# A change to a kernel

A Trainium2 kernel in Tile. Each change is traced through the code before it is run; then its result is given, and at the end why.

## The inputs

From the reference program:

~~~python
D_MODEL = 2048
BATCH = 1
SEQ = 512
DEPTH = 1
DEC_BATCH = 1
DEC_SEQ = 64
PAST_LEN = 256
CHUNK = 64
D_MIX = D_MODEL
D_RWKV = D_MIX // 2
D_S5 = D_MIX - D_RWKV
HEAD_SIZE = 64
N_HEADS = D_RWKV // HEAD_SIZE
DECAY_LORA = 64
AAA_LORA = 64
GATE_LORA = 160
N_SHIFT = 3 * D_RWKV + DECAY_LORA + AAA_LORA + GATE_LORA
N_IN = N_SHIFT + D_S5
S5_GROUP = 16
S5_GROUPS = D_S5 // S5_GROUP
S5_STATE = 64
D_FF = -(-8 * D_MODEL // (3 * 256)) * 256
ALPHA = (2 * DEPTH) ** 0.25
BETA = (8 * DEPTH) ** -0.25
LN_EPS = 1e-5
GN_EPS = 64e-5
kernel_name = 'rwkv7_s5_hymba_streaming_step'
_first_inputs = setup_inputs
~~~

The reference program's inputs, by name, type and shape:

~~~text
x_prompt: float32 [1, 512, 2048]
x_sample: float32 [1, 64, 2048]
cache_shift: float32 [1, 1, 1, 3360]
state_wkv: float32 [1, 1, 16, 64, 64]
state_s5_re: float32 [1, 1, 64, 64]
state_s5_im: float32 [1, 1, 64, 64]
ln_in_g: float32 [2048]
ln_in_b: float32 [2048]
w_in: float32 [1, 2048, 4384]
mu_shift: float32 [1, 3360]
w0: float32 [1, 1024]
w_lora_up: float32 [1, 64, 1024]
a0: float32 [1, 1024]
a_lora_up: float32 [1, 64, 1024]
g_lora_up: float32 [1, 160, 1024]
k_k: float32 [1, 1024]
k_a: float32 [1, 1024]
r_k: float32 [1, 16, 64]
gn_g: float32 [1, 1024]
gn_b: float32 [1, 1024]
s5_a_re: float32 [1, 64, 64]
s5_a_im: float32 [1, 64, 64]
s5_log_dt: float32 [1, 64]
s5_b_re: float32 [1, 64, 64, 16]
s5_b_im: float32 [1, 64, 64, 16]
s5_c_re: float32 [1, 64, 16, 64]
s5_c_im: float32 [1, 64, 16, 64]
s5_d: float32 [1, 64, 16]
glu_w: float32 [1, 1024, 1024]
glu_b: float32 [1, 1024]
w_out: float32 [1, 2048, 2048]
ln1_g: float32 [1, 2048]
ln1_b: float32 [1, 2048]
ffn_w1: float32 [1, 2048, 5632]
ffn_w3: float32 [1, 2048, 5632]
ffn_w2: float32 [1, 5632, 2048]
ln2_g: float32 [1, 2048]
ln2_b: float32 [1, 2048]
~~~

## The kernel

This version passes the check below. Parts that the changes do not touch are left out, as marked.

~~~python
import math
from contextlib import ExitStack
import concourse.bass as bass
import concourse.tile as tile
from concourse import mybir
from concourse._compat import with_exitstack
F32 = mybir.dt.float32
F32R = mybir.dt.float32r
I32 = mybir.dt.int32
AF = mybir.ActivationFunctionType
ALU = mybir.AluOpType
AX = mybir.AxisListType
PSUM = bass.MemoryType.PSUM
DRAM = bass.MemoryType.DRAM
P = 128
D = 2048
KT = 16
NT = 576
HF = 288
NCH = 9
C = 64
NSH = 3360
DFF = 5632
NG = 72
ALPHA = 2.0 ** 0.25
GN_EPS = 64e-5
LN_EPS = 1e-5
DEC = math.exp(-0.5)
_CONSTS = {}
# ... lines 30 to 46 left out
HC = C // 2
NCONST = 3 * P + HC + 3 * C + 2
@with_exitstack
def tile_hybrid_step(ctx: ExitStack, tc: tile.TileContext, a, o, dbg=None):
    nc = tc.nc
    dbg = dbg or {}
    V = nc.vector
    S = nc.scalar
    T = nc.tensor
    G = nc.gpsimd
    cst = ctx.enter_context(tc.tile_pool(name="cst", bufs=1))
    drp = ctx.enter_context(tc.tile_pool(name="drp", bufs=1, space=DRAM))
    big = ctx.enter_context(tc.tile_pool(name="big", bufs=4))
    wraw = ctx.enter_context(tc.tile_pool(name="wraw", bufs=3))
    wsp = ctx.enter_context(tc.tile_pool(name="wsp", bufs=3))
    tp2 = ctx.enter_context(tc.tile_pool(name="tp2", bufs=3))
    cons = cst.tile([P, NCONST], F32, name="cons")
# ... lines 64 to 70 left out
    def dump(name, ap):
        if name in dbg:
            nc.sync.dma_start(dbg[name], ap)
    def dump_at(name, ap, *idx):
        if name in dbg:
            nc.sync.dma_start(dbg[name][idx], ap)
    def bc(ap, n):
        return ap.unsqueeze(len(ap.shape)).broadcast_to([*ap.shape, n])
    def bcm(ap, n):
        return ap.unsqueeze(1).broadcast_to([ap.shape[0], n, *ap.shape[1:]])
    def h2(ap):
        return ap.rearrange("p (a b) -> p a b", a=2)
    def tt(out, x, y, op):
        V.tensor_tensor(out, x, y, op)
    def stt(out, x, s, y, op0, op1):
        V.scalar_tensor_tensor(out, x, s, y, op0, op1)
    def rsqrt(pool, xe, eps=None):
        shp = list(xe.shape)
        if eps is not None:
            x, xe = xe, pool.tile(shp, F32, tag="rs_x", name="rs_x")
            V.tensor_scalar(xe, x, eps, None, ALU.add)
        y = pool.tile(shp, F32, tag="rs_y", name="rs_y")
        t1 = pool.tile(shp, F32, tag="rs_t", name="rs_t")
# ... lines 94 to 102 left out
    def mm(out, w, x, **kw):
        T.matmul(out, w, x, **kw)
        m, n = w.shape[-1], x.free_size() if hasattr(x, "free_size") else math.prod(x.shape[1:])
        if w.dtype == F32R:
            Clock.t += max(n / 2.4 + 3, m * 0.81)
        else:
            Clock.t += 2 * max(n / 1.2 + 3, m * 0.83, 27) * (1 if m == P else 0.75)
    def tr(out, x, i_):
        T.transpose(out, x, i_)
        Clock.t += max(x.shape[-1], x.shape[0]) * 0.85
    def flip(out, in_, q):
        mm(out, in_, ident[q, q], start=True, stop=True, skip_group_check=True)
# ... lines 115 to 118 left out
    pd = psA.enter_context(tc.tile_pool(name="pd", bufs=2, space=PSUM))
    psr = psA.enter_context(tc.tile_pool(name="psr", bufs=1, space=PSUM))
    def small(tag):
        return psr.tile([P, 512], F32, tag=tag, name=tag)
    def t2_(nm):
        return tp2.tile([P, NT], F32, tag="t", name=nm)
    def flat(name):
        ap = a[name]
        pat = {1: "n -> n", 2: "o n -> (o n)", 3: "o n k -> (o n k)", 4: "o p q n -> (o p q n)"}[len(ap.shape)]
        return ap if len(ap.shape) == 1 else ap.rearrange(pat)
    real = {"mu": "mu_shift", "cache": "cache_shift", "s5_d": "s5_d"}
    def load_vecs(group, gi, pool):
        n = sum(k for _, k in group)
        nat = pool.tile([n, P], F32, name=f"nat{gi}")
        r0 = 0
# ... lines 134 to 143 left out
        pv = cst.tile([P, n], F32, name=f"pv{gi}")
        V.tensor_copy(pv, pt[:, :n])
        r0 = 0
# ... lines 147 to 149 left out
    xh = [big.tile([P, 8, NT], F32R, tag="big", name=f"xh{i}") for i in range(2)]
    xl = [big.tile([P, 8, NT], F32R, tag="big", name=f"xl{i}") for i in range(2)]
    x0d = drp.tile([D, NT], F32, name="x0d")
    od = drp.tile([D // 2, NT], F32, name="od")
    ud = drp.tile([D // 2, 8, NG], F32, name="ud")
    yd = drp.tile([D // 2, 8, NG], F32, name="yd")
    zd = drp.tile([D // 2, NT], F32, name="zd")
    rtd = [drp.tile([P, 32, NG], F32, name=f"rtd{i}") for i in range(2)]
    rkd = drp.tile([D // 2 * 3, NT], F32, name="rkd")
    bvd = drp.tile([D // 2, NT], F32, name="bvd")
    lwd = drp.tile([3, D // 2, NT], F32, name="lwd")
    md = [drp.tile([2, NCH, C, C], F32, name=f"md{i}") for i in range(2)]
    td = [drp.tile([2, NCH, C, C], F32, name=f"td{i}") for i in range(2)]
    kd = drp.tile([D // 2, 8, P], F32, name="kd")
    rk = ExitStack()
    rc = rk.enter_context(tc.tile_pool(name="rc", bufs=1))
    shp = rk.enter_context(tc.tile_pool(name="shp", bufs=1))
    pbp = rk.enter_context(tc.tile_pool(name="pbp", bufs=1))
    lrx = ExitStack()
    lr = lrx.enter_context(tc.tile_pool(name="lr", bufs=1, side="right"))
    with tc.tile_pool(name="lnp", bufs=1) as lnp, tc.tile_pool(name="lns", bufs=2) as lns, \
            tc.tile_pool(name="lnx", bufs=16) as lnx:
        xs = []
        toks = [(a["x_prompt"][0, 128 * i:128 * i + 128, :], 128) for i in range(4)] + [(a["x_sample"][0], 64)]
        for i, (src, n) in enumerate(toks):
            xt = lnp.tile([n, D], F32, name=f"xt{i}")
# ... lines 176 to 180 left out
        mv = lns.tile([P, 5, 2], F32, name="mv")
        V.memset(mv[:, 4, :], 1.0)
        def moments(i):
            xt, n = xs[i]
            st = lns.tile([n, 4, 6], F32, name="st")
            for q in range(4):
                V.bn_stats(st[:, q, :], xt[:, 512 * q:512 * q + 512])
            V.bn_aggr(mv[:n, i, :], st)
        def scale(i0, i1):
            rs = rsqrt(lns, mv[:, i0:i1, 1], LN_EPS)
            nb = lns.tile([P, i1 - i0], F32, name="nb")
            stt(nb, mv[:, i0:i1, 0], -1.0, rs, ALU.mult, ALU.mult)
            for i in range(i0, i1):
                (xt, n), j = xs[i], i - i0
                if i:
                    V.tensor_scalar(xt, xt, mv[:n, i, 0:1], rs[:n, j:j + 1], ALU.subtract, ALU.mult)
                else:
                    S.activation(xt, xt, AF.Identity, bias=nb[:n, j:j + 1], scale=rs[:n, j:j + 1])
        late = []
        def turn_in(k, i0, i1):
# ... lines 201 to 205 left out
            x = lnx.tile([P, 320], F32, tag="x", name="x")[:, :t1 - t0]
# ... lines 207 to 231 left out
    dp = cst.tile([P, 80], F32, name="dp")
# ... lines 233 to 244 left out
    def load4(src):
        raw = wraw.tile([P, 512], F32, tag="raw", name="raw")
        nc.sync.dma_start(raw.rearrange("p (k c) -> p k c", c=P), src.rearrange("(k p) c -> p k c", p=P))
        wh = wsp.tile([P, 512], F32R, tag="wh", name="wh")
        wl = wsp.tile([P, 512], F32R, tag="wl", name="wl")
        S.copy(wh, raw)
        tt(wl, raw, wh.bitcast(F32), ALU.subtract)
        return [(wh[:, P * k:P * k + P], wl[:, P * k:P * k + P]) for k in range(4)]
    def gmm3(ps, ws, xhk, xlk, first, last):
        for h in range(2):
            n = 0
            for w, xh_, xl_ in zip(ws, xhk, xlk):
                for wp_, xp in ((w[0], xh_), (w[0], xl_), (w[1], xh_)):
                    mm(ps[h], wp_, xp[:, h * HF:(h + 1) * HF], start=first and n == 0, stop=last and n == 11)
                    n += 1
                    if n % 4 == 0:
                        yield 0
    def halves(tag="pb"):
        return [pd.tile([P, 512], F32, tag=tag, name=tag)[:, :HF] for _ in range(2)]
    def gproj(src, col, xhs, xls):
        ps = halves()
        n4 = 2 * len(xhs)
        for q in range(n4):
            with tc.high_priority(offset=Clock.lead):
                ws = load4(src[q * 512:(q + 1) * 512, col:col + P])
            yield from gmm3(ps, ws, [xhs[q // 2][:, (q % 2) * 4 + k, :] for k in range(4)],
                            [xls[q // 2][:, (q % 2) * 4 + k, :] for k in range(4)], q == 0, q == n4 - 1)
        return ps
    def run(g):
        while True:
            try:
                next(g)
            except StopIteration as e:
                return e.value
    def proj(*args):
        return run(gproj(*args))
    def projs(srcs, xhs, xls):
        ps = [halves() for _ in srcs]
        n4 = 2 * len(xhs)
        for q in range(n4):
            for (src, col), p_ in zip(srcs, ps):
                with tc.high_priority(offset=Clock.lead):
                    ws = load4(src[q * 512:(q + 1) * 512, col:col + P])
                run(gmm3(p_, ws, [xhs[q // 2][:, (q % 2) * 4 + k, :] for k in range(4)],
                         [xls[q // 2][:, (q % 2) * 4 + k, :] for k in range(4)], q == 0, q == n4 - 1))
        return ps
    def hs(ap):
        return [ap[:, :HF], ap[:, HF:NT]]
    w_in = a["w_in"][0]
    nsh = rc.tile([P, 2, 27], F32, name="nsh")
    def gshifted(col, i):
        ps = yield from gproj(w_in, col, xh, xl)
        pb = pbp.tile([P, NT + 1], F32, tag="pbuf", name="pbuf")
        V.memset(pb[:, 0:1], 0.0)
        for d_, p_ in zip(hs(pb[:, 1:]), ps):
            S.copy(d_, p_)
        out = shp.tile([P, NT], F32, tag="psh", name="psh")
# ... lines 302 to 304 left out
        fix = pbp.tile([P, 1], F32, tag="fix", name="fix")
# ... lines 306 to 309 left out
    def shifted(*args):
        return run(gshifted(*args))
    def u_tile(bt):
        ps = proj(w_in, NSH + bt * P, xh, xl)
        ut = t2_("ut").rearrange("p (j n) -> p j n", j=8)
        for h in range(2):
            S.copy(ut[:, ::-1, 36 * h:36 * h + 36].rearrange("p j n -> p n j"),
                   ps[h].rearrange("p (n j) -> p n j", j=8))
        nc.sync.dma_start(ud[bt * P:(bt + 1) * P], ut)
# ... lines 319 to 321 left out
    s5c = s5x.enter_context(tc.tile_pool(name="s5c", bufs=1))
    s5p = s5x.enter_context(tc.tile_pool(name="s5p", bufs=8))
    rtp = ExitStack()
    rtb = rtp.enter_context(tc.tile_pool(name="rtb", bufs=1))
    def t5_(nm):
        return s5p.tile([P, NT], F32, tag="t5", name=nm)
    if True:
        M = 32
        natre = rtb.tile([32, 7, P], F32, name="natre")
        for i, nm in enumerate(("s5_a_re", "s5_a_im", "state_s5_re", "state_s5_im")):
            nc.sync.dma_start(natre[:, i, :], (a[nm][0] if i < 2 else a[nm][0, 0]).rearrange("(m e) p -> m (e p)", e=2))
        ld = s5c.tile([32, 2], F32, name="ld")
        nc.sync.dma_start(ld, a["s5_log_dt"][0].rearrange("(m e) -> m e", e=2))
        V.tensor_copy(natre[:, 4, :].rearrange("m (e p) -> m e p", e=2), bc(ld, 64))
        for i, nm in enumerate(("state_s5_re", "state_s5_im")):
# ... lines 337 to 340 left out
        sp = s5c.tile([P, 7, M], F32, name="sp")
# ... lines 342 to 344 left out
        def tmp(name, n=M):
            return rtb.tile([P, n], F32, tag=name, name=name)
        MAGIC = 12582912.0
# ... lines 348 to 370 left out
        rho = s5c.tile([P, M], F32, name="rho")
# ... lines 372 to 378 left out
        c1 = 6.28125
        c2 = 1.9350051879882812e-03
# ... lines 381 to 385 left out
        r2 = tmp("r2")
# ... lines 387 to 398 left out
        ure = s5c.tile([P, M], F32, name="ure")
        uim = s5c.tile([P, M], F32, name="uim")
# ... lines 401 to 407 left out
            def v(t):
                if len(sh) == 1:
                    return t
                if len(sh) == 2:
                    return t.rearrange("p (a b) -> p a b", a=sh[0])
                return t.rearrange("p (a b c) -> p a b c", a=sh[0], b=sh[1])
# ... lines 414 to 420 left out
        def renorm(re, im):
            m1, m2 = tmp("m1"), tmp("m2")
            tt(m1, re, re, ALU.mult)
            tt(m2, im, im, ALU.mult)
            tt(m1, m1, m2, ALU.add)
            V.tensor_scalar(m1, m1, -0.5, 1.5, ALU.mult, ALU.add)
            tt(re, re, m1, ALU.mult)
            tt(im, im, m1, ALU.mult)
        pwre = s5c.tile([P, 9, M], F32, name="pwre")
        pwim = s5c.tile([P, 9, M], F32, name="pwim")
# ... lines 431 to 444 left out
        rtre = rtb.tile([P, M, NG], F32, name="rtre")
        rtim = rtb.tile([P, M, NG], F32, name="rtim")
# ... lines 447 to 465 left out
        t2 = tmp("t2")
# ... lines 467 to 475 left out
        fre = s5c.tile([P, M], F32, name="fre")
        fim = s5c.tile([P, M], F32, name="fim")
# ... lines 478 to 480 left out
        lh = s5c.tile([P, 2, M], F32, name="lh")
        cmul(lh[:, 0], lh[:, 1], pwre[:, 8, :], pwim[:, 8, :], h0re, h0im, M)
        hfin = s5c.tile([P, 2, 2, M], F32, name="hfin")
        bre = t5_("bre")[:, :512].rearrange("p (m k) -> p m k", k=16)
        bim = t5_("bim")[:, :512].rearrange("p (m k) -> p m k", k=16)
        for t_, nm in ((bre, "s5_b_re"), (bim, "s5_b_im")):
            for e in range(2):
                nc.sync.dma_start(t_[64 * e:64 * e + 64], a[nm][0, e::2].rearrange("m p k -> p m k"))
        bbre = s5c.tile([P, M, 16], F32, name="bbre")
        bbim = s5c.tile([P, M, 16], F32, name="bbim")
        cmul(bbre, bbim, bre, bim, bc(fre, 16), bc(fim, 16), 512)
        ct = s5c.tile([P, 2, 2, M, 16], F32, name="ct")
        pws = s5c.tile([P, 2, 2, 9, M], F32, name="pws")
# ... lines 494 to 512 left out
        s5w = s5x.enter_context(tc.tile_pool(name="s5w", bufs=2))
        def matrices(bt):
# ... lines 515 to 517 left out
            cl = s5w.tile([P, 2, 4, 9, 16], F32, name="cl")
# ... lines 519 to 528 left out
            bqt = s5w.tile([P, 2, 4, P], F32, name="bqt")
# ... lines 530 to 534 left out
            bd = s5w.tile([P, 2, 4, 2, 16], F32, name="bd", bufs=1)
# ... lines 536 to 545 left out
            ks = s5w.tile([P, 240], F32, name="ks", bufs=1)
# ... lines 547 to 551 left out
            tp = s5w.tile([P, 8, P], F32, name="tp")
# ... lines 553 to 555 left out
        def pair(nm):
            return t5_(nm).rearrange("p (i m n) -> p i m n", i=2, m=4)
        def states(bt, cl, bqt, tp):
            ms = slice(4 * bt, 4 * bt + 4)
            u8 = s5w.tile([P, 8, NG], F32, name="u8")
# ... lines 561 to 584 left out
            xs_ = s5w.tile([P, 2, 4, NG + 1], F32, name="xs")
# ... lines 586 to 609 left out
    ldc, lrt, sgh, sgl, sgb = (lr.tile([P, NT], F32R, name=nm) for nm in ("ldc", "lrt", "sgh", "sgl", "sgb"))
    lo_, hi_ = slice(0, 64), slice(64, 128)
    s_ = shifted(3072, 24)
# ... lines 613 to 617 left out
    for i, col in enumerate((3200, NSH - P)):
        s_ = shifted(col, 25 + i)
        S.activation(s_, s_, AF.Tanh, scale=0.5)
# ... lines 621 to 630 left out
    QS = (slice(0, 64), slice(64, 128))
    def lora(pairs, tag):
        for h in range(2):
            ps = small(tag)[:, :HF]
            for i, (w_, x_) in enumerate(pairs):
                mm(ps, w_, x_[:, h * HF:(h + 1) * HF], start=i == 0, stop=i == len(pairs) - 1)
            yield slice(h * HF, (h + 1) * HF), ps
    def lowrank(hp):
        h1, fs = slice(hp, hp + 1), hp * P
        raw = lr.tile([P, 4, P], F32, tag="raw", name="raw")
# ... lines 641 to 646 left out
        uh = lr.tile([P, 4, P], F32R, tag="uh", name="uh")
        ul = lr.tile([P, 3, P], F32R, tag="ul", name="ul")
# ... lines 649 to 663 left out
    def grkv(i, hp):
        t_ = yield from gshifted(1024 * i + hp * P, 8 * i + hp)
        nc.sync.dma_start(rkd[1024 * i + hp * P:1024 * i + hp * P + P, :], t_)
    def jn(ap):
        return ap.rearrange("p (n j) -> p j n", j=8)
    def gelu(i):
        yt, u_ = t2_("ta"), t2_("tb")
        nc.sync.dma_start(yt, yd[i * P:(i + 1) * P].rearrange("p j n -> p (j n)"))
        nc.sync.dma_start(u_, ud[i * P:(i + 1) * P].rearrange("p j n -> p (j n)"))
        ytv = yt.rearrange("p (j n) -> p j n", j=8)
        stt(ytv, u_.rearrange("p (j n) -> p j n", j=8)[:, ::-1, :], par["s5_d"][:, i:i + 1], ytv, ALU.mult, ALU.add)
        z = t2_("tc")
        S.activation(jn(z), ytv, AF.Gelu_apprx_tanh)
        nc.sync.dma_start(zd[i * P:(i + 1) * P], z)
# ... lines 678 to 695 left out
    for i, nm in enumerate(("s5re_p", "s5im_p", "s5re_s", "s5im_s")):
# ... lines 697 to 700 left out
    xp_ = rk.enter_context(tc.tile_pool(name="xp", bufs=1))
    wp = rk.enter_context(tc.tile_pool(name="wp", bufs=5))
    r1 = rk.enter_context(tc.tile_pool(name="r1", bufs=1))
    r2 = rk.enter_context(tc.tile_pool(name="r2", bufs=2))
    r3 = rk.enter_context(tc.tile_pool(name="r3", bufs=3))
# ... lines 706 to 711 left out
    def cv(ap):
        return ap.rearrange("p (c t) -> p c t", t=C)
    def wt(name):
        return wp.tile([P, NT], F32, tag="w", name=name)
    class Weave:
        def __init__(self, *streams):
            self.streams = [[g, Clock.t, None] for g in streams]
            self.marks = {}
        def mark(self, name, after=0.0):
            self.marks[name] = Clock.t + after
# ... lines 722 to 740 left out
    class Pair:
        def __init__(self, hp):
            self.hp, self.h1 = hp, slice(hp, hp + 1)
        def prep(self):
            hp, h1, fs = self.hp, self.h1, self.hp * P
            def ld(nm, src):
                t_ = xp_.tile([P, NT], F32, tag=nm, name=nm)
                nc.sync.dma_start(t_, src[fs:fs + P])
                return t_
# ... lines 750 to 752 left out
            self.sn = r1.tile([P, C], F32, tag="sn", name="sn")
# ... lines 754 to 756 left out
            B = wt("B")
# ... lines 758 to 768 left out
            nm = r1.tile([P, 5, 2], F32, tag="nm", name="nm")
            nmw = [wt("nmw")[:, :4 * P].rearrange("p (b h f) -> p b h f", h=2, f=C),
                   r1.tile([C, 1, 2, C], F32, tag="nmw", name="nmw1")]
# ... lines 772 to 789 left out
            L = wt("L")
# ... lines 791 to 798 left out
            self.dc = dc = r3.tile([P, NCH], F32, tag="dc", name="dc")
            S.copy(dc, cv(De)[:, :, C - 1])
            self.AR = AR = r3.tile([P, 2, NCH, 2, C], F32, tag="AR", name="AR")
# ... lines 802 to 807 left out
            self.v = r1.tile([P, C + NT], F32, tag="xv", name="xv")
# ... lines 809 to 811 left out
            self.KB = KB = r1.tile([P, NCH, 2, C], F32, tag="KB", name="KB")
# ... lines 813 to 823 left out
        def scores(self):
            AR, KB = self.AR, self.KB
            self.M = M = r2.tile([P, NCH, C], F32, tag="M", name="M")
            self.Q = Q = r3.tile([P, NCH, C], F32, tag="Q", name="Q")
# ... lines 828 to 844 left out
        def flips(self):
            KB, k = self.KB, 0
            self.BK = BK = r2.tile([P, 2, NCH, C], F32, tag="BK", name="BK")
            self.SV = SV = r2.tile([P, 2, NCH, C], F32, tag="SV", name="SV")
# ... lines 849 to 877 left out
        def blocks(self):
            mt, tb = md[self.hp % 2], td[self.hp % 2]
            nl = 8 * NCH
            mb = r1.tile([nl, 16, 16], F32, tag="mb", name="mb")
            ib = r1.tile([nl, 16, 16], F32, tag="ib", name="ib")
            tmp_ = r1.tile([nl, 64], F32, tag="tmpb", name="tmpb")
# ... lines 884 to 898 left out
            self.Tt = Tt = r2.tile([P, NCH, C], F32, tag="Tt", name="Tt")
            for h in range(2):
                nc.sync.dma_start(Tt[QS[h]], tb[h].rearrange("c t s -> t c s"))
        def levels(self):
            M, Tt = self.M, self.Tt
            Gt = r1.tile([P, NCH, C], F32, tag="Gt", name="Gt")
            F_ = r1.tile([P, NCH, HC], F32, tag="F", name="F")
            V.transpose(Gt.rearrange(fl), Tt.rearrange(fl))
            kw = dict(start=True, stop=True, skip_group_check=True)
            def ev(ap):
                return ap.rearrange("p c (k i b) -> p c k i b", i=2, b=16)[:, :, :, 0, :]
            def evk(ap):
                return ap.rearrange("p (k i b) -> p k i b", i=2, b=16)[:, :, 0, :]
            W = NCH * HC
# ... lines 913 to 945 left out
            BK, Q = self.BK, self.Q
# ... lines 947 to 960 left out
        def chain(self):
            AR, SV, BK, Q, dc = self.AR, self.SV, self.BK, self.Q, self.dc
            kw = dict(skip_group_check=True)
            fin = r2.tile([P, 2, C], F32, tag="fin", name="fin")
            y8 = r1.tile([P, C], F32, tag="y8", name="y8s")
            for c in (8, *range(8)):
# ... lines 967 to 975 left out
                sd = r2.tile([P, C], F32, tag="sd", name="sd")
# ... lines 977 to 992 left out
            self.yc = yc = r1.tile([P, 5, P], F32, tag="yc", name="yc")
# ... lines 994 to 999 left out
        def out(self):
            h1, fs, yc = self.h1, self.hp * P, self.yc
            gbv = r1.tile([P, NT], F32, tag="gbv", name="gbv")
# ... lines 1003 to 1011 left out
            st = r1.tile([P, 10, 6], F32, tag="gst", name="gst")
            mv = r1.tile([P, 10, 2], F32, tag="gmv", name="gmv")
# ... lines 1014 to 1018 left out
            nb = r1.tile([P, 10], F32, tag="gnb", name="gnb")
# ... lines 1020 to 1040 left out
            gbv = r1.tile([P, NT], F32, tag="gbv", name="gbv")
# ... lines 1042 to 1046 left out
    def dense():
# ... lines 1048 to 1051 left out
        zh, zl, o5h, o5l = (big.tile([P, 8, NT], F32R, tag="big", name=nm) for nm in ("zh", "zl", "o5h", "o5l"))
# ... lines 1053 to 1067 left out
        acc.extend(big.tile([P, 2, 8, HF], F32, tag="big", name=f"acc{i}") for i in range(2))
# ... lines 1069 to 1074 left out
    def hot(g, n):
        while True:
            with tc.high_priority(offset=n):
                try:
                    w = next(g)
                except StopIteration:
                    return
            yield w
    pairs = [Pair(hp) for hp in range(8)]
    def first():
        for p in pairs:
            yield f"prep{p.hp}"
            yield from p.scores()
            yield f"chain{p.hp - 2}"
            yield from p.flips()
            wv.mark(f"free{p.hp}")
            yield f"levels{p.hp - 2}"
            p.blocks()
            wv.mark(f"blocks{p.hp}", 19000)
    def zeroth():
        for p in pairs:
            yield f"rkv{p.hp}"
            yield from p.prep()
    def second():
        for p in pairs:
            yield f"blocks{p.hp}"
            yield from hot(p.levels(), 300)
            wv.mark(f"levels{p.hp}")
            wv.mark(f"ready{p.hp}", 1500)
    def third():
        for p in pairs:
            yield f"ready{p.hp}"
            yield from hot(p.chain(), 300)
            wv.mark(f"chain{p.hp}")
            wv.mark(f"out{p.hp}", 4000)
            yield f"outs{p.hp - 1}"
    def fourth():
        for p in pairs:
            yield f"out{p.hp}"
            yield from p.out()
            wv.mark(f"outs{p.hp}")
# ... lines 1116 to 1127 left out
    nso = rc.tile([54, P], F32, name="nso")
    V.tensor_copy(nso, pns[:54, :P])
    for s_i, nm in enumerate(("shift_p", "shift_s")):
# ... lines 1131 to 1134 left out
    big2 = ctx.enter_context(tc.tile_pool(name="big2", bufs=4))
    lnt = ctx.enter_context(tc.tile_pool(name="lnt", bufs=1))
    fraw = ctx.enter_context(tc.tile_pool(name="fraw", bufs=2))
    ones = lnt.tile([P, P], F32, name="ones")
    V.memset(ones, 1.0)
    onesD = lnt.tile([P, P], F32, name="onesD")
    V.memset(onesD, 1.0 / P)
    def w5(nm):
        return lnt.tile([P, NT], F32, tag="w5", name=nm, bufs=5)
    class Stats:
        def __init__(self):
            self.n = 0
            self.c, self.sd, self.sq = (w5(nm) for nm in ("c", "sd", "sq"))
        def add(self, x):
            if self.n == 0:
                ps = halves()
                for h, (c_, p_) in enumerate(zip(hs(self.c), ps)):
                    T.matmul(p_, onesD, x[:, h], start=True, stop=True)
                    S.copy(c_, p_)
                tt(h2(self.sd), x, h2(self.c), ALU.subtract)
                S.activation(self.sq, self.sd, AF.Square)
            else:
                d, q = w5("d"), w5("q")
                tt(h2(d), x, h2(self.c), ALU.subtract)
                S.activation(q, d, AF.Square)
                tt(self.sd, self.sd, d, ALU.add)
                tt(self.sq, self.sq, q, ALU.add)
            self.n += 1
        def mean(self):
            m = w5("mean")
            for m_, p_, c_ in zip(hs(m), self.ps, hs(self.c)):
                stt(m_, p_, 1.0 / KT, c_, ALU.mult, ALU.add)
            return m
        def sums(self):
            pv = small("st")
            for j, x in enumerate((self.sd, self.sq)):
                for i in range(5):
                    n = min(P, NT - i * P)
                    T.matmul(pv[:n, 5 * j + i:5 * j + i + 1], x[:, i * P:i * P + n], onesD[:, 0:1], start=True,
                             stop=True, skip_group_check=True)
            self.ps = halves()
            for p_, s_ in zip(self.ps, hs(self.sd)):
                T.matmul(p_, onesD, s_, start=True, stop=True)
            return pv
        def rstd(self, pv):
            vr = lnt.tile([P, 10], F32, name="vr")
            V.memset(vr[:, :5], 0.0)
            V.memset(vr[:, 5:], 1.0)
            parts = ((slice(0, P), slice(0, 4), slice(5, 9)), (slice(0, 64), slice(4, 5), slice(9, 10)))
            for q_, i, j in parts:
                V.tensor_scalar(vr[q_, j], pv[q_, j], 1.0 / KT, LN_EPS, ALU.mult, ALU.add)
            for q_, i, j in parts:
                V.tensor_scalar(vr[q_, i], pv[q_, i], 1.0 / KT, None, ALU.mult)
            for q_, i, j in parts:
                tt(vr[q_, i], vr[q_, i], vr[q_, i], ALU.mult)
            tt(vr[:, :5], vr[:, 5:], vr[:, :5], ALU.subtract)
            rcol = rsqrt(lnt, vr[:, :5])
            rps = [small("sm")[:, :HF], small("fi")[:, :HF]]
            for i in range(5):
                n = min(P, NT - i * P)
                dg = lnt.tile([P, P], F32, tag="dg", name="dg", bufs=3)
                V.tensor_scalar(dg[:n, :n], ident[:n, :n], rcol[:n, i:i + 1], None, ALU.mult)
                j = i * P
                while j < i * P + n:
                    e = min(i * P + n, (j // HF + 1) * HF)
                    T.matmul(rps[j // HF][:, j % HF:j % HF + e - j], ones[:n], dg[:n, j - i * P:e - i * P],
                             start=True, stop=True, skip_group_check=True)
                    j = e
            return rps
    orh = big2.tile([P, 8, NT], F32R, tag="big2", name="orh")
    orl = big2.tile([P, 8, NT], F32R, tag="big2", name="orl")
    for i in range(8):
        t_ = t2_("tb")
        nc.sync.dma_start(t_, od[i * P:(i + 1) * P, :])
        S.copy(orh[:, i, :], t_)
        tt(orl[:, i, :], t_, orh[:, i, :].bitcast(F32), ALU.subtract)
    stats = Stats()
    for m in range(16):
        ps = proj(w_out, m * P, [orh], [orl])
        av = acc[m // 8][:, :, m % 8, :]
        for h, p_ in enumerate(ps):
            tt(av[:, h], p_, av[:, h], ALU.add)
        stats.add(av)
    x1d = drp.tile([D, NT], F32, name="x1d")
    gd = drp.tile([DFF, NT], F32, name="gd")
    pv = stats.sums()
    rps = stats.rstd(pv)
    mean = stats.mean()
    rstd = w5("rstd")
    for d_, p_ in zip(hs(rstd), rps):
        S.copy(d_, p_)
    def split(dst, ks, q):
        S.copy(dst[:, 0, ks], q)
        tt(dst[:, 1, ks], q, dst[:, 0, ks].bitcast(F32), ALU.subtract)
    xq = {}
    for n_, (p_, tg) in zip((1, 2, 5, 3, 6, 7, 4), ((big2, "big2"), (big2, "big2"), (big, "big"), (big, "big"),
                                                    (big2, "big2"), (big2, "big2"), (big, "big"))):
        if n_ != 4:
            xq[n_] = p_.tile([P, 2, 8, HF], F32R, tag=tg, name=f"xq{n_}")
    xq4 = [None]
    for kh in range(2):
        ks = slice(4 * kh, 4 * kh + 4)
        def norm(j, h):
            q = acc[j][:, h, ks]
            ts = slice(h * HF, (h + 1) * HF)
            tt(q, q, bcm(mean[:, ts], 4), ALU.subtract)
            tt(q, q, bcm(rstd[:, ts], 4), ALU.mult)
            for k in range(4):
                m = 8 * j + 4 * kh + k
                S.activation(q[:, k], q[:, k], AF.Identity, bias=par["ln1_b"][:, m:m + 1],
                             scale=par["ln1_g"][:, m:m + 1])
            r0 = (8 * j + 4 * kh) * P
            nc.sync.dma_start(x1d[r0:r0 + 4 * P, ts].rearrange("(k p) n -> p k n", p=P), q)
            return q
        b11 = norm(0, 0)
        split(xq[1], ks, b11)
        b21 = norm(1, 0)
        split(xq[2], ks, b21)
        b12 = norm(0, 1)
        tt(b11, b12, b11, ALU.subtract)
        split(xq[5], ks, b11)
        b22 = norm(1, 1)
        tt(b12, b22, b12, ALU.subtract)
        split(xq[3], ks, b22)
        tt(b22, b22, b11, ALU.subtract)
        split(xq[6], ks, b22)
        split(xq[7], ks, b12)
        tt(b21, b21, b22, ALU.subtract)
    xq[4] = big.tile([P, 2, 8, HF], F32R, tag="big", name="xq4")
# ... lines 1264 to 1268 left out
    pd = psB.enter_context(tc.tile_pool(name="pd2", bufs=8, space=PSUM))
    def bank(n=HF):
        return pd.tile([P, 512], F32, tag="pb", name="pb")[:, :n]
    def stationary(src, r1, r2, col, order):
        raw = fraw.tile([P, 8, 256], F32, tag="fr", name="fr")
        for i, r in enumerate((r1, r2)):
            nc.sync.dma_start(raw[:, 4 * i:4 * i + 4], src[r:r + 512, col:col + 256].rearrange("(k p) c -> p k c", p=P))
        blk = {(i, j): raw[:, 4 * j:4 * j + 4, i * P:i * P + P] for i in range(2) for j in range(2)}
        def s_(nm):
            return wraw.tile([P, 512], F32, tag="raw", name=nm).rearrange("p (k c) -> p k c", c=P)
        ops, out = {1: blk[0, 0], 2: blk[0, 1], 4: blk[1, 1]}, {}
        s1, s2, s3 = s_("s1"), s_("s2"), s_("s3")
        tt(s1, blk[1, 0], blk[1, 1], ALU.add)
        G.tensor_tensor(s3, blk[0, 0], blk[1, 0], ALU.subtract)
        tt(s2, s1, blk[0, 0], ALU.subtract)
        ops[5], ops[6], ops[7] = s1, s2, s3
        for n_ in order:
            if n_ == 3:
                ops[3] = blk[0, 1]
            x = ops[n_]
            wh = wsp.tile([P, 512], F32R, tag="wh", name="wh").rearrange("p (k c) -> p k c", c=P)
            wl = wsp.tile([P, 512], F32R, tag="wl", name="wl").rearrange("p (k c) -> p k c", c=P)
            S.copy(wh, x)
            tt(wl, x, wh.bitcast(F32), ALU.subtract)
            out[n_] = (wh, wl)
            if n_ == 2:
                G.tensor_tensor(blk[0, 1], blk[0, 1], s2, ALU.subtract)
        return out
    def product(ps, w, x, first, last):
        n = 0
        for k in range(4):
            for w_, x_ in ((w[0], x[0]), (w[0], x[1]), (w[1], x[0])):
                T.matmul(ps, w_[:, k], x_[:, k], start=first and n == 0, stop=last and n == 11)
                n += 1
    UP = (1, 2, 5, 6, 7, 3, 4)
    w1, w3, w2 = a["ffn_w1"][0], a["ffn_w3"][0], a["ffn_w2"][0]
    def up(src, col):
        ps = {n_: bank() for n_ in UP}
        for q in range(2):
            with tc.high_priority(offset=250):
                ws = stationary(src, 512 * q, 1024 + 512 * q, col, UP)
            for n_ in UP:
                x = xq[n_]
                product(ps[n_], ws[n_], [x[:, i, 4 * q:4 * q + 4] for i in range(2)], q == 0, q == 1)
        c = [t2_("c1"), t2_("c2")]
        e, f = hs(w5("e")), hs(w5("f"))
        S.copy(e[0], ps[1])
        tt(hs(c[0])[0], ps[2], e[0], ALU.add)
        tt(e[1], ps[6], e[0], ALU.add)
        tt(f[0], ps[5], e[1], ALU.add)
        tt(f[1], ps[7], e[1], ALU.add)
        tt(hs(c[1])[1], ps[5], f[1], ALU.add)
        tt(hs(c[0])[1], ps[3], f[0], ALU.add)
        tt(hs(c[1])[0], ps[4], f[1], ALU.add)
        return c
    for m in range(0, DFF // P, 2):
        sg = up(w1, m * P)
        for x in sg:
            S.activation(x, x, AF.Silu)
        for i, (x, y) in enumerate(zip(sg, up(w3, m * P))):
            G.tensor_tensor(y, x, y, ALU.mult)
            nc.sync.dma_start(gd[(m + i) * P:(m + i + 1) * P], y)
    DOWN = (1, 2, 6, 5, 7, 3, 4)
    NCK = 5
    place, room = [], []
    def operand():
        n = len(place)
        if n % 2 == 0:
            p_, tg = ((big, "big"), (big2, "big2"))[n // 2 % 2]
            room.append(p_.tile([P, 2, 2, 4, HF], F32R, tag=tg, name="gq"))
        place.append(room[-1][:, n % 2])
        return place[-1]
    def moving(ck):
        g = big2.tile([P, 2, 2, 4, HF], F32, tag="big2", name="g")
        for j in range(2):
            r0 = (8 * ck + 4 * j) * P
            for h in range(2):
                nc.sync.dma_start(g[:, j, h], gd[r0:r0 + 4 * P, h * HF:h * HF + HF].rearrange("(k p) n -> p k n", p=P))
        b = {(j, h): g[:, j, h] for j in range(2) for h in range(2)}
        out = {}
        def sp(n_, q):
            out[n_] = operand()
            S.copy(out[n_][:, 0], q)
            tt(out[n_][:, 1], q, out[n_][:, 0].bitcast(F32), ALU.subtract)
        sp(1, b[0, 0])
        sp(2, b[1, 0])
        tt(b[0, 0], b[0, 1], b[0, 0], ALU.subtract)
        t2 = t2_("t2"), t2_("t2")
        t2 = [x for t_ in t2 for x in hs(t_)]
        for k in range(4):
            G.tensor_tensor(t2[k], b[1, 1][:, k], b[0, 0][:, k], ALU.subtract)
        out[6] = operand()
        for k in range(4):
            S.copy(out[6][:, 0, k], t2[k])
            tt(out[6][:, 1, k], t2[k], out[6][:, 0, k].bitcast(F32), ALU.subtract)
            G.tensor_tensor(b[1, 0][:, k], b[1, 0][:, k], t2[k], ALU.subtract)
        sp(5, b[0, 0])
        tt(b[0, 1], b[1, 1], b[0, 1], ALU.subtract)
        sp(7, b[0, 1])
        sp(3, b[1, 1])
        sp(4, b[1, 0])
        return out
    acc = [big.tile([P, 8, NT], F32, tag="big", name=f"acd{i}") for i in range(2)]
    for i in range(2):
        nc.sync.dma_start(acc[i], x1d[1024 * i:1024 * i + 1024].rearrange("(k p) n -> p k n", p=P))
    def fold(d_, ps, ck):
        if ck == 0:
            stt(d_, d_, ALPHA, ps, ALU.mult, ALU.add)
        else:
            tt(d_, ps, d_, ALU.add)
    for ck in range(NCK):
        with tc.high_priority(offset=600):
            gq = moving(ck)
        for m in range(0, 16, 2):
            with tc.high_priority(offset=250):
                ws = stationary(w2, 1024 * ck, 1024 * ck + 512, m * P, DOWN)
            c1, c2 = (hs(acc[m // 8][:, m % 8 + i]) for i in range(2))
            pa, pb_, pc = bank(), bank(), bank()
            e, f = hs(w5("e")), hs(w5("f"))
            for n_ in DOWN:
                ps, first, last = {1: (pa, True, False), 2: (pb_, True, True), 6: (pa, False, False), 5: (pc, True, False),
                                   7: (pa, False, False), 3: (pc, False, True), 4: (pa, False, True)}[n_]
                x = gq[n_]
                n = 0
                for k in range(4):
                    for w_, x_ in ((ws[n_][0], x[:, 0]), (ws[n_][0], x[:, 1]), (ws[n_][1], x[:, 0])):
                        T.matmul(ps, w_[:, k], x_[:, k], start=first and n == 0, stop=n == 11, skip_group_check=True)
                        n += 1
                if n_ == 1:
                    S.copy(e[0], pa)
                elif n_ == 2:
                    fold(c1[0], pb_, ck)
                    G.tensor_tensor(c1[0], c1[0], e[0], ALU.add)
                elif n_ == 6:
                    S.copy(e[1], pa)
                elif n_ == 5:
                    fold(c2[1], pc, ck)
                elif n_ == 7:
                    S.copy(f[0], pa)
                    G.tensor_tensor(c2[1], c2[1], f[0], ALU.add)
                elif n_ == 3:
                    fold(c1[1], pc, ck)
                    G.tensor_tensor(c1[1], c1[1], e[1], ALU.add)
                else:
                    fold(c2[0], pa, ck)
    NB = 4
    r0 = 8 * NCK * P
    gs = big.tile([P, 2, NB, NT], F32R, tag="big", name="gs")
    gh, gl = gs[:, 0], gs[:, 1]
    for k in range(NB):
        t_ = t2_("gt")
        nc.sync.dma_start(t_, gd[r0 + k * P:r0 + (k + 1) * P])
        S.copy(gh[:, k], t_)
        tt(gl[:, k], t_, gh[:, k].bitcast(F32), ALU.subtract)
    def down(m, ws, c_):
        ps = bank(c_.stop - c_.start)
        n = 0
        for k in range(NB):
            for w_, x_ in ((ws[k][0], gh), (ws[k][0], gl), (ws[k][1], gh)):
                T.matmul(ps, w_, x_[:, k, c_], start=n == 0, stop=n == 3 * NB - 1)
                n += 1
        d_ = acc[m // 8][:, m % 8, c_]
        tt(d_, ps, d_, ALU.add)
    def turn(m, tiles):
        for i in tiles:
            n = min(P, NT - i * P)
            pt = bank(512)
            for k in range(4):
                T.transpose(pt[:n, k * P:(k + 1) * P], acc[m // 8][:, m % 8 + k, i * P:i * P + n], ident)
            y = yt[i][:n, m * P:(m + 4) * P]
            S.copy(y, pt[:n])
            V.bn_stats(st2[:n, i, m // 4, :], y)
    def norm2(tiles):
# ... lines 1442 to 1446 left out
        for i in tiles:
            n = min(P, NT - i * P)
            dst = o["y_p"][0, P * i:P * i + P, :] if i < 4 else o["y_s"][0]
            for c_ in (slice(0, D // 2), slice(D // 2, D)):
                y = yt[i][:n, c_]
                stt(y, y, mv2[:n, i, 0:1], gb[:n, 0, c_], ALU.subtract, ALU.mult)
                stt(y, y, rs[:n, i - tiles[0]:i - tiles[0] + 1], gb[:n, 1, c_], ALU.mult, ALU.add)
                nc.sync.dma_start(dst[:, c_], y)
    st2 = lnt.tile([P, 5, 4, 6], F32, name="st2")
    mv2 = lnt.tile([P, 5, 2], F32, name="mv2")
    V.memset(mv2, 1.0)
    gb = big2.tile([P, 2, D], F32, tag="big2", name="gb")
    for i, nm in enumerate(("ln2_g", "ln2_b")):
        nc.sync.dma_start(gb[:, i], a[nm][0].partition_broadcast(P))
    yt = [t_[:, i] for t_ in (big2.tile([P, 2, D], F32, tag="big2", name="yt0"),
                              big2.tile([P, 2, D], F32, tag="big2", name="yt1"),
                              big2.tile([P, 2, D], F32, tag="big2", name="yt2")) for i in range(2)][1:]
    for toks, tiles in ((slice(256, NT), (2, 3, 4)), (slice(0, 256), (0, 1))):
        for m in range(16):
            with tc.high_priority(offset=Clock.lead):
                ws = load4(w2[r0:r0 + NB * P, m * P:(m + 1) * P])
            down(m, ws, toks)
            if m % 4 == 3:
                turn(m - 3, tiles)
        norm2(tiles)
    psB.close()
_INS = ['x_prompt', 'x_sample', 'cache_shift', 'state_wkv', 'state_s5_re', 'state_s5_im', 'ln_in_g', 'ln_in_b',
# ... lines 1474 to 1476 left out
_OUTS = [("y_p", (1, 512, 2048)), ("y_s", (1, 64, 2048)), ("shift_p", (1, 1, 1, NSH)), ("wkv_p", (1, 1, 16, 64, 64)),
         ("s5re_p", (1, 1, 64, 64)), ("s5im_p", (1, 1, 64, 64)), ("shift_s", (1, 1, 1, NSH)),
         ("wkv_s", (1, 1, 16, 64, 64)), ("s5re_s", (1, 1, 64, 64)), ("s5im_s", (1, 1, 64, 64))]
def kernel(**inputs):
# ... lines 1481 to 1485 left out
    for name in _INS + ["const"]:
        x = _const_arrays() if name == "const" else _np.ascontiguousarray(inputs[name])
        arrays[f"in_{name}_dram"] = x
        a[name] = nc.dram_tensor(f"in_{name}_dram", x.shape, mybir.dt.from_np(x.dtype), kind="ExternalInput").ap()
    for name, shape in _OUTS:
        o[name] = nc.dram_tensor(f"out_{name}_dram", shape, F32, kind="ExternalOutput").ap()
# ... lines 1492 to 1496 left out
~~~

## The check

Each version is built for the chip and then run in the instruction-level simulator with its race detector on. The run must end, and the outputs must be finite and agree with the reference within bounds. A version can fail by a data race, a semaphore race, a deadlock, NaN or inf, wrong values, a read of memory that it has not written, or a refusal by the build. The simulator fills memory that was never written with NaN and refuses most reads of bytes that still belong to an earlier tile. Tile gives a tile its slot at its first write; tiles of one tag take their slots in the order in which the code first writes them, while other ready work may be reordered; a deadlock over slots is found when the kernel is built.

## Change 1, to the kernel above

~~~diff
--- before.py
+++ after.py
@@ -1216,7 +1216,8 @@
             tt(av[:, h], p_, av[:, h], ALU.add)
         stats.add(av)
     x1d = drp.tile([D, NT], F32, name="x1d")
-    gd = drp.tile([DFF, NT], F32, name="gd")
+    gd = drp.tile([4 * P, NT], F32, name="gd")
+    gp = drp.tile([20, 8, P, HF], F32, name="gp")
     pv = stats.sums()
     rps = stats.rstd(pv)
     mean = stats.mean()
@@ -1251,15 +1252,15 @@
         b21 = norm(1, 0)
         split(xq[2], ks, b21)
         b12 = norm(0, 1)
-        tt(b11, b12, b11, ALU.subtract)
+        tt(b11, b11, b12, ALU.subtract)
         split(xq[5], ks, b11)
         b22 = norm(1, 1)
         tt(b12, b22, b12, ALU.subtract)
         split(xq[3], ks, b22)
-        tt(b22, b22, b11, ALU.subtract)
+        stt(b22, b11, -1.0, b22, ALU.mult, ALU.subtract)
         split(xq[6], ks, b22)
         split(xq[7], ks, b12)
-        tt(b21, b21, b22, ALU.subtract)
+        stt(b21, b22, -1.0, b21, ALU.mult, ALU.subtract)
     xq[4] = big.tile([P, 2, 8, HF], F32R, tag="big", name="xq4")
     for kh in range(2):
         ks = slice(4 * kh, 4 * kh + 4)
@@ -1269,30 +1270,32 @@
     pd = psB.enter_context(tc.tile_pool(name="pd2", bufs=8, space=PSUM))
     def bank(n=HF):
         return pd.tile([P, 512], F32, tag="pb", name="pb")[:, :n]
-    def stationary(src, r1, r2, col, order):
-        raw = fraw.tile([P, 8, 256], F32, tag="fr", name="fr")
-        for i, r in enumerate((r1, r2)):
-            nc.sync.dma_start(raw[:, 4 * i:4 * i + 4], src[r:r + 512, col:col + 256].rearrange("(k p) c -> p k c", p=P))
-        blk = {(i, j): raw[:, 4 * j:4 * j + 4, i * P:i * P + P] for i in range(2) for j in range(2)}
-        def s_(nm):
-            return wraw.tile([P, 512], F32, tag="raw", name=nm).rearrange("p (k c) -> p k c", c=P)
-        ops, out = {1: blk[0, 0], 2: blk[0, 1], 4: blk[1, 1]}, {}
-        s1, s2, s3 = s_("s1"), s_("s2"), s_("s3")
-        tt(s1, blk[1, 0], blk[1, 1], ALU.add)
-        G.tensor_tensor(s3, blk[0, 0], blk[1, 0], ALU.subtract)
-        tt(s2, s1, blk[0, 0], ALU.subtract)
-        ops[5], ops[6], ops[7] = s1, s2, s3
+    def stationary(halves, col, order):
+        def rows(i, j, n=1):
+            return halves[j][:, :, col + i * P:col + (i + n) * P]
+        def t_(nm):
+            return fraw.tile([P, 4, P], F32, tag=nm, name=nm)
+        a11, s1, s3 = t_("a11"), t_("s1"), t_("s3")
+        a2 = fraw.tile([P, 4, 2 * P], F32, tag="a2", name="a2")
+        nc.sync.dma_start(a11, rows(0, 0))
+        nc.sync.dma_start(s1, rows(1, 0))
+        nc.sync.dma_start(s3, rows(0, 0))
+        nc.gpsimd.dma_start(s1, rows(1, 1), accum_op=ALU.add)
+        nc.gpsimd.dma_start(s3, rows(1, 0), accum_op=ALU.add)
+        nc.sync.dma_start(a2, rows(0, 1, 2))
+        a12, a22 = a2[:, :, :P], a2[:, :, P:]
+        s2 = wraw.tile([P, 512], F32, tag="raw", name="s2").rearrange("p (k c) -> p k c", c=P)
+        ops, out = {1: a11, 2: a12, 3: a12, 4: a22, 5: s1, 6: s2, 7: s3}, {}
         for n_ in order:
-            if n_ == 3:
-                ops[3] = blk[0, 1]
+            if n_ == 6:
+                tt(s2, s1, a11, ALU.add)
+                tt(a12, a12, s2, ALU.add)
             x = ops[n_]
             wh = wsp.tile([P, 512], F32R, tag="wh", name="wh").rearrange("p (k c) -> p k c", c=P)
             wl = wsp.tile([P, 512], F32R, tag="wl", name="wl").rearrange("p (k c) -> p k c", c=P)
             S.copy(wh, x)
             tt(wl, x, wh.bitcast(F32), ALU.subtract)
             out[n_] = (wh, wl)
-            if n_ == 2:
-                G.tensor_tensor(blk[0, 1], blk[0, 1], s2, ALU.subtract)
         return out
     def product(ps, w, x, first, last):
         n = 0
@@ -1306,7 +1309,8 @@
         ps = {n_: bank() for n_ in UP}
         for q in range(2):
             with tc.high_priority(offset=250):
-                ws = stationary(src, 512 * q, 1024 + 512 * q, col, UP)
+                ws = stationary([src[r:r + 512].rearrange("(k p) c -> p k c", p=P) for r in (512 * q, 1024 + 512 * q)],
+                                col, UP)
             for n_ in UP:
                 x = xq[n_]
                 product(ps[n_], ws[n_], [x[:, i, 4 * q:4 * q + 4] for i in range(2)], q == 0, q == 1)
@@ -1321,13 +1325,27 @@
         tt(hs(c[0])[1], ps[3], f[0], ALU.add)
         tt(hs(c[1])[0], ps[4], f[1], ALU.add)
         return c
-    for m in range(0, DFF // P, 2):
-        sg = up(w1, m * P)
-        for x in sg:
-            S.activation(x, x, AF.Silu)
-        for i, (x, y) in enumerate(zip(sg, up(w3, m * P))):
-            G.tensor_tensor(y, x, y, ALU.mult)
-            nc.sync.dma_start(gd[(m + i) * P:(m + i + 1) * P], y)
+    for i in range(DFF // P // 2):
+        sg = up(w1, 2 * i * P)
+        for x, sign in zip(sg, (1.0, -1.0)):
+            S.activation(x, x, AF.Silu, scale=sign)
+        g = up(w3, 2 * i * P)
+        tt(g[0], sg[0], g[0], ALU.mult)
+        stt(g[1], g[1], -1.0, sg[1], ALU.mult, ALU.mult)
+        if i >= 20:
+            for k in range(2):
+                r0 = (2 * (i - 20) + k) * P
+                nc.sync.dma_start(gd[r0:r0 + P], g[k])
+            continue
+        (b11, b12), (b21, b22) = hs(g[0]), hs(g[1])
+        n1, t3 = hs(w5("n1"))
+        n2, n4 = hs(w5("n2"))
+        tt(n1, b11, b12, ALU.subtract)
+        tt(t3, b22, b12, ALU.subtract)
+        stt(n2, n1, -1.0, b22, ALU.mult, ALU.subtract)
+        stt(n4, n2, -1.0, b21, ALU.mult, ALU.subtract)
+        for n_, x in ((1, b11), (2, b21), (3, b22), (4, n4), (5, n1), (6, n2), (7, t3)):
+            nc.sync.dma_start(gp[i, n_], x)
     DOWN = (1, 2, 6, 5, 7, 3, 4)
     NCK = 5
     place, room = [], []
@@ -1338,50 +1356,30 @@
             room.append(p_.tile([P, 2, 2, 4, HF], F32R, tag=tg, name="gq"))
         place.append(room[-1][:, n % 2])
         return place[-1]
+    stg = big2.tile([P, 4, 4, HF], F32, tag="big2", name="stg")
     def moving(ck):
-        g = big2.tile([P, 2, 2, 4, HF], F32, tag="big2", name="g")
-        for j in range(2):
-            r0 = (8 * ck + 4 * j) * P
-            for h in range(2):
-                nc.sync.dma_start(g[:, j, h], gd[r0:r0 + 4 * P, h * HF:h * HF + HF].rearrange("(k p) n -> p k n", p=P))
-        b = {(j, h): g[:, j, h] for j in range(2) for h in range(2)}
         out = {}
-        def sp(n_, q):
+        for n_ in DOWN:
+            q = stg[:, len(place) % 4]
+            nc.sync.dma_start(q, gp[4 * ck:4 * ck + 4, n_].rearrange("k p n -> p k n"))
             out[n_] = operand()
             S.copy(out[n_][:, 0], q)
             tt(out[n_][:, 1], q, out[n_][:, 0].bitcast(F32), ALU.subtract)
-        sp(1, b[0, 0])
-        sp(2, b[1, 0])
-        tt(b[0, 0], b[0, 1], b[0, 0], ALU.subtract)
-        t2 = t2_("t2"), t2_("t2")
-        t2 = [x for t_ in t2 for x in hs(t_)]
-        for k in range(4):
-            G.tensor_tensor(t2[k], b[1, 1][:, k], b[0, 0][:, k], ALU.subtract)
-        out[6] = operand()
-        for k in range(4):
-            S.copy(out[6][:, 0, k], t2[k])
-            tt(out[6][:, 1, k], t2[k], out[6][:, 0, k].bitcast(F32), ALU.subtract)
-            G.tensor_tensor(b[1, 0][:, k], b[1, 0][:, k], t2[k], ALU.subtract)
-        sp(5, b[0, 0])
-        tt(b[0, 1], b[1, 1], b[0, 1], ALU.subtract)
-        sp(7, b[0, 1])
-        sp(3, b[1, 1])
-        sp(4, b[1, 0])
         return out
     acc = [big.tile([P, 8, NT], F32, tag="big", name=f"acd{i}") for i in range(2)]
     for i in range(2):
         nc.sync.dma_start(acc[i], x1d[1024 * i:1024 * i + 1024].rearrange("(k p) n -> p k n", p=P))
-    def fold(d_, ps, ck):
+    def fold(d_, ps, ck, op):
         if ck == 0:
-            stt(d_, d_, ALPHA, ps, ALU.mult, ALU.add)
+            stt(d_, d_, ALPHA, ps, ALU.mult, op)
         else:
-            tt(d_, ps, d_, ALU.add)
+            tt(d_, d_, ps, op)
     for ck in range(NCK):
         with tc.high_priority(offset=600):
             gq = moving(ck)
         for m in range(0, 16, 2):
             with tc.high_priority(offset=250):
-                ws = stationary(w2, 1024 * ck, 1024 * ck + 512, m * P, DOWN)
+                ws = stationary(w2[1024 * ck:1024 * ck + 1024].rearrange("(k t p) c -> t p k c", t=2, p=P), m * P, DOWN)
             c1, c2 = (hs(acc[m // 8][:, m % 8 + i]) for i in range(2))
             pa, pb_, pc = bank(), bank(), bank()
             e, f = hs(w5("e")), hs(w5("f"))
@@ -1397,27 +1395,27 @@
                 if n_ == 1:
                     S.copy(e[0], pa)
                 elif n_ == 2:
-                    fold(c1[0], pb_, ck)
+                    fold(c1[0], pb_, ck, ALU.add)
                     G.tensor_tensor(c1[0], c1[0], e[0], ALU.add)
                 elif n_ == 6:
                     S.copy(e[1], pa)
                 elif n_ == 5:
-                    fold(c2[1], pc, ck)
+                    fold(c2[1], pc, ck, ALU.subtract)
                 elif n_ == 7:
                     S.copy(f[0], pa)
-                    G.tensor_tensor(c2[1], c2[1], f[0], ALU.add)
+                    G.tensor_tensor(c2[1], c2[1], f[0], ALU.subtract)
                 elif n_ == 3:
-                    fold(c1[1], pc, ck)
+                    fold(c1[1], pc, ck, ALU.add)
                     G.tensor_tensor(c1[1], c1[1], e[1], ALU.add)
                 else:
-                    fold(c2[0], pa, ck)
+                    fold(c2[0], pa, ck, ALU.subtract)
     NB = 4
     r0 = 8 * NCK * P
     gs = big.tile([P, 2, NB, NT], F32R, tag="big", name="gs")
     gh, gl = gs[:, 0], gs[:, 1]
     for k in range(NB):
         t_ = t2_("gt")
-        nc.sync.dma_start(t_, gd[r0 + k * P:r0 + (k + 1) * P])
+        nc.sync.dma_start(t_, gd[k * P:(k + 1) * P])
         S.copy(gh[:, k], t_)
         tt(gl[:, k], t_, gh[:, k].bitcast(F32), ALU.subtract)
     def down(m, ws, c_):
~~~

### Trace

1. Hunks in order.
 - `gd` shrinks to `[4 * P, NT]`. A new DRAM tile `gp` `[20, 8, P, HF]` joins pool `drp`.
 - The norm hunk changes signs in the blocks feeding `xq[5]`, `xq[6]` and what stays in `b21` (tag `big`).
 - `stationary` is rewritten: pool `fraw` gets tags `a11`, `s1`, `s3`, `a2`. Two gpsimd DMAs carry `accum_op=ALU.add`, and only `s2` uses `wraw`.
 - `up` passes a list of two source views.
 - The gate loop runs 22 pairs with signs, takes `n1` and `n2` from tag `w5`, and writes `gp` or `gd`.
 - `moving` stages through one `stg` tile (tag `big2`) in quarters.
 - `fold` takes an op, the down views of `w2` interleave halves, and the tail reads `gd` from row 0.

2. Signs of the weights. The old forms were S1 = A21+A22, S2 = S1-A11, S3 = A11-A21, S4 = A12-S2. The new tiles are `s1` = A21+A22, `s3` = A11+A21, `s2` = s1+A11, and `a12` += s2. If A21 and A22 are replaced by their negatives, the old forms become -s1, -s2, s3 and A12+s2, and A22 becomes -a22. So products 5, 6 and 4 need negated moving operands, while 1, 2, 3 and 7 keep theirs. The second output row then comes out negated.

3. Moving side in the norm hunk. `tt(b11, b11, b12, ALU.subtract)` gives B11-B12 = -T1, which suits 5. `b12` becomes B22-B12 = T3. `stt(b22, b11, -1.0, b22, ALU.mult, ALU.subtract)` gives T1-B22 = -T2, which suits 6. `stt(b21, b22, -1.0, b21, ...)` gives T2-B21, the negative of the old B21-T2, which suits 4. `split(xq[3], ks, b22)` still precedes the overwrite of `b22`. The copy into `xq[4]` is partly left out; the tile it must draw on is unchanged.

4. Does the negated row get undone? `up` recombines as before, so `c[1]` is the negative of the true row. `S.activation(x, x, AF.Silu, scale=sign)` with -1.0 gives silu of the true value. `stt(g[1], g[1], -1.0, sg[1], ALU.mult, ALU.mult)` negates the w3 side. The Trainium skill's ScalarE activation page gives func(scale*in+bias), so the scale acts inside the function. Both gate rows have their true sign.

5. Stored operands. `n1` = B11-B12, `t3` = B22-B12, `n2` = -n1-B22 = -T2, `n4` = -n2-B21 = T2-B21. The list writes 1:b11, 2:b21, 3:b22, 4:n4, 5:n1, 6:n2, 7:t3, matching step 2. `hs` gives two [P, 288] views, equal to `gp[i, n_]`.

6. Pairing of K. Pair i holds row block 2i in `g[0]` and 2i+1 in `g[1]`. `"(k t p) c -> t p k c"` puts row 1024*ck + 256*k + 128*t + p in half t, block k. For ck=0, k=0: rows 0 and 128, pair 0. For ck=2, k=3: blocks 22 and 23, pair 11 = 4*2+3. For ck=4, k=3: blocks 38 and 39, pair 19. `gp[4 * ck:4 * ck + 4, n_]` reads pairs 0-3 up to 16-19, all written, and index 0 of the second dim is never read. Pairs 20 and 21 go to `gd` rows 0..511, and the tail weights start at `r0` = 5120 = block 40. The two sides agree.

7. Down recombination. `pa` holds P1, then +P6 (e[1] = U2), +P7 (f[0] = U3), +P4. `c1[0]` gains P2+P1. `c2[1]` loses P5, then U3. `c1[1]` gains P5+P3 and U2. `c2[0]` loses U3+P4. For ck=0 `stt(d_, d_, ALPHA, ps, ALU.mult, op)` computes ALPHA*d - ps, and later trips compute `d_ - ps`. The operand order was turned for exactly this. Each VectorE op has one PSUM input, and the GpSimd ops touch only SBUF.

8. Order inside `stationary`. UP is 1,2,5,6,7,3,4. Operand 2 is copied from `a12` first; at 6, `s2` and then `a12` are formed; 3 reads the new `a12`. DOWN is 1,2,6,5,7,3,4, which meets the same order. `a2` loads `rows(0, 1, 2)`, columns col..col+255 of half 1, giving A12 and A22. The parameter `halves` hides the function only inside `stationary`, which never calls it.

9. Is the accumulating DMA ordered and legal? `nc.sync.dma_start(s1, rows(1, 0))` is followed by `nc.gpsimd.dma_start(s1, rows(1, 1), accum_op=ALU.add)`. The skill's DMA page allows accumulate only from GpSimd and warns that it must wait for the earlier DMA's semaphore. Both name the tile `s1`, so Tile records the overlapping writes and generates the wait. `tt(s2, s1, a11, ALU.add)` and the copy of operand 5 read after it by the same tracking. Source and destination are fp32 with 128 partitions and 512-byte runs, each element named once. `s3` has the same shape.

10. Do `gate` tiles jam? Tag `t` has 3 slots. `sg` holds two and the second `c1` takes the third. The second `c2` needs `sg[0]` free, which needs `tt(g[0], sg[0], g[0], ...)`, which needs only both halves of `c[0]`: ps[2]+e[0] and ps[3]+f[0]. Neither needs `c2`, so ready work can go ahead. Tag `w5` has 5 slots: e, f, e, f, n1, n2 are each released by their own readers and DMAs, with no loop back.

11. Rooms in the down phase. `stg` is 4*4*288*4 = 18432 B, the slot size of `big2`. It holds one slot to the end of `moving(4)`, leaving 3 in `big2`. `big` has 2 beside `acd0` and `acd1`. ck=0 uses operands 0-6, rooms 0 and 2 in `big`, 1 and 3 in `big2`. ck=1 uses 7-13: room 3's other half, room 4 (waits for 0), 5 (free slot), 6 (waits for 2). ck=2 uses 14-20, rooms 7-10: 7 takes room 1's slot, 8 room 4's, 9 room 3's, 10 room 6's. ck=4 uses 28-34, rooms 14-17: 14 and 16 take the slots of 10 and 12 after ck=3, while 15 and 17 find `big2` slots. Every wait is on an earlier chunk's matmuls.

12. Quarter reuse of `stg`: operand n loads quarter n%4 after the `S.copy` and `tt` of operand n-4. Operand 12 waits for operand 8, which waits for room 0, freed by ck=0. No ck=0 instruction depends on operand 12, so a queue built in dependency order has no cycle. Afterwards `gb` and three `yt` tiles fill the 4 freed `big2` slots.

13. Space. `fraw` grows from 16384 B to 2*(3*2048+4096) = 20480 B. With `rk` taken as closed: big and big2 147456, wraw 6144, wsp 12288, tp2 6912, fraw 20480, w5 11520, ones and onesD 1024, dg 1536, st2 480, small lnt tiles about 224. That is 208064. `cons` adds 2464 and `dp` 320, giving 210848. The SBUF page leaves about 208 KiB, so about 2144 B remain for `pv*` and unseen tiles. The `pv` widths are left out (`load_vecs`); if there are two groups of at most 128 columns, they take at most 1024 B. That fits, though unseen `cst` or `norm2` tiles keep this open.

14. Weighing. The algebra, pairing, indices and slots close. The riskiest new access is the accumulate into `s1` and `s3`, closed by both DMAs naming the same tile before `tt(s2, s1, a11, ALU.add)`. The remaining doubt is the thin SBUF margin. The forecast is that the version passes.

Verdict before the run: it passes the check (chance of passing: 82 in 100).

### Result

The version passed the check. It also gave the right result on a Trainium2 chip.

## Why change 1 passed

A near version was refused by the build:

~~~text
ValueError: Not enough space for pool "fraw" with 22 kb per partition, max_allocated=0 in MemoryType.SB. There was 21.1875 kb per partition left
  Pool allocated at kernel.py:1137
  line 1491, in kernel: tile_hybrid_step(tc, a, o)
~~~

From that version to this one:

~~~diff
--- before.py
+++ after.py
@@ -1285,5 +1285,5 @@
         nc.sync.dma_start(a2, rows(0, 1, 2))
         a12, a22 = a2[:, :, :P], a2[:, :, P:]
-        s2 = fraw.tile([P, 4, P], F32, tag="s2", name="s2", bufs=1)
+        s2 = wraw.tile([P, 512], F32, tag="raw", name="s2").rearrange("p (k c) -> p k c", c=P)
         ops, out = {1: a11, 2: a12, 3: a12, 4: a22, 5: s1, 6: s2, 7: s3}, {}
         for n_ in order:
~~~

SBUF is where this rewrite is tightest. `fraw` has `bufs=2`. Its tags `a11`, `s1` and `s3` take 2048 B each and `a2` takes 4096 B, so the pool needs 2*(3*2048+4096) = 20480 B.

The near version also put `s2` there with `bufs=1`, adding 2048 B for 22528 B. That is the 22 kb in the message, against 21.1875 kb (21696 B) left, so it was 832 B over.

The passing line is `s2 = wraw.tile([P, 512], F32, tag="raw", name="s2")`. It takes one of the three 2048 B slots `wraw` already reserves, adds nothing, and leaves 1216 B. The rule comes from the message: a pool must fit in what is left when it is placed.

The borrowed slot is safe for the data. `s2` is written at `n_ == 6`, and `a12` is updated from it before operand 3 is read. Tile orders the slot's reuse.

The sign changes also agree. With A21 and A22 negated, the old operands 5, 6 and 4 become the negatives of `s1`, `s2` and `a22`. Moving operands 5, 6 and 4 are negated too. The negated second row is undone by `scale=sign`, by the `-1.0` in `stt(g[1], ...)`, and by `ALU.subtract` in `fold` and in the GpSimd `tensor_tensor` on `c2[1]`.

The trace in hindsight. The forecast was right. Step 13 reached the real tight place: its 208064 and 210848 recount correctly, and `fraw` at 20480 B is exact. The message settles its doubt about "unseen `cst` or `norm2` tiles": 21696 B were left for `fraw`, so 1216 B remain. That is 928 B less than the step's 2144, mostly taken by tiles it had not counted. Its bound for the `pv*` tiles rested on left-out lines of `load_vecs` and a guess at two groups; the closing of `rk` was assumed as well. Steps 2 to 8 carry the sign algebra and the row pairing, which the correct outputs bear out. Step 3 left the copy into `xq[4]` open; the result settles it. Steps 10 to 12, on slots, hold, since the build found no deadlock.

To carry over. When a rewrite gives a double-buffered pool new tags, add up each tag's bytes times its own `bufs` against the space left, and note which temporaries borrow a slot from a pool already reserved.
